# A change to a kernel

A Trainium2 kernel in raw Bass. Each change is traced through the code before it is run; then its result is given, and at the end why.

## The inputs

From the reference program:

~~~python
D_MODEL = 1024
BATCH = 1
SEQ = 512
DEPTH = 1
DEC_BATCH = 1
DEC_SEQ = 256
PAST_LEN = 128
SSM_EXPAND = 2
D_INNER = SSM_EXPAND * D_MODEL
SSM_HEAD_DIM = 64
SSM_HEADS = D_INNER // SSM_HEAD_DIM
SSM_GROUPS = 8
HEADS_PER_GROUP = SSM_HEADS // SSM_GROUPS
D_STATE = 128
CONV_K = 5
CHUNK = 128
CONV_CH = D_INNER + 2 * SSM_GROUPS * D_STATE
DT_MIN = 1e-3
DT_MAX = 1e-1
POOL_WIDTH = D_MODEL
POOL_WINDOWS = (2, 4, 8, 16)
POOL_GROUPS = len(POOL_WINDOWS)
POOL_GROUP_DIM = POOL_WIDTH // POOL_GROUPS
N_EXPERTS = 16
CAPACITY_FACTOR = 2
EXPERT_FF = 2816
EPS = 1e-6
IN_COLS = D_INNER + CONV_CH + 2 * SSM_HEADS + POOL_WIDTH + 2 * D_MODEL
kernel_name = "hybrid_ssd_pool_ec_encoder"
~~~

The reference program's inputs, by name, type and shape:

~~~text
x_prompt: float32 [1, 512, 1024]
x_sample: float32 [1, 256, 1024]
norm_mix_w: float32 [1, 1024]
w_in: float32 [1, 1024, 9280]
conv_w: float32 [1, 5, 4096]
conv_b: float32 [1, 4096]
dt_bias_f: float32 [1, 32]
dt_bias_b: float32 [1, 32]
a_log_f: float32 [1, 32]
a_log_b: float32 [1, 32]
d_skip: float32 [1, 32]
ssm_norm_w: float32 [1, 2048]
w_ssm_out: float32 [1, 2048, 1024]
w_pool: float32 [1, 4, 256, 256]
pool_scale: float32 [1, 1024]
w_o: float32 [1, 1024, 1024]
norm_ffn_w: float32 [1, 1024]
w_router: float32 [1, 1024, 16]
w_gate: float32 [1, 16, 1024, 2816]
w_up: float32 [1, 16, 1024, 2816]
w_down: float32 [1, 16, 2816, 1024]
norm_final_w: float32 [1024]
~~~

## The kernel

This version passes the check below. Parts that the changes do not touch are left out, as marked.

~~~python
from contextlib import ExitStack
import concourse.bass as bass
from concourse import mybir
F32 = mybir.dt.float32
F32R = mybir.dt.float32r
I32 = mybir.dt.int32
ALU = mybir.AluOpType
ACT = mybir.ActivationFunctionType
AX_X = mybir.AxisListType.X
SP, Pool, Activation, PE, DVE = (mybir.EngineType.SP, mybir.EngineType.Pool, mybir.EngineType.Activation,
                                 mybir.EngineType.PE, mybir.EngineType.DVE)
P = 128
D = 1024
KD = D // P
SEQS = (512, 256)
T = sum(SEQS)
NT = T // P
NTP = SEQS[0] // P
# ... lines 19 to 28 left out
WINDOWS = (2, 4, 8, 16)
PB = 8
POOL_IN = PB + SEQS[0] + 2 * PB + SEQS[1] + PB
E = 16
CAPS = tuple(2 * s // E for s in SEQS)
SLOTS = sum(CAPS)
FT = 2816 // P
UNITS = (2,) * 5 + (1,) + (2,) * 5 + (1,)
NU = len(UNITS)
RAW = 3
UT = max(UNITS)
TURN_AT = 5
UW = UT * P * (2 * KD + KD)
# ... lines 42 to 58 left out
    return nc.Fori(first, end, engines=[engine], hint_back_edge=True)
# ... lines 60 to 66 left out
class Alloc:
# ... lines 68 to 71 left out
    def sb(self, name, shape, dt=F32):
        return self.ctx.enter_context(self.nc.sbuf_tensor(name, shape, dt))
    def ps(self, name, shape):
        return self.ctx.enter_context(self.nc.psum_tensor(name, shape, F32))
# ... lines 76 to 80 left out
    def sems(self, *names):
        return [self.sem(n) for n in names]
def prepare(nc, A, cst, h_hi, h_lo, head_tab, acs):
    with ExitStack() as ctx:
# ... lines 85 to 108 left out
        m_x = a.sems(*[f"m_x{c}" for c in range(NT)])
        m_xT, m_small, m_const, m_acs = a.sems("m_xT", "m_small", "m_const", "m_acs")
        s_ssq, s_rstd, s_diag, s_bc, s_hT = a.sems("s_ssq", "s_rstd", "s_diag", "s_bc", "s_hT")
        s_dt, s_dve, s_act, s_cum, s_cumT, s_copy = a.sems("s_dt", "s_dve", "s_act", "s_cum", "s_cumT", "s_copy")
        s_hh = a.sem("s_hh")
        s_neg, s_absv, s_ones, s_dA, s_de = a.sems("s_neg", "s_absv", "s_ones", "s_dA", "s_de")
# ... lines 115 to 122 left out
        def _(sp):
# ... lines 124 to 133 left out
        def _(pool):
# ... lines 135 to 142 left out
        def _(act):
# ... lines 144 to 156 left out
            for k in range(KD):
                act.wait_ge(s_hT, k + 1)
                act.activation(h_hi[:, k, :], hT[:, k, :], ACT.Copy).then_inc(s_hh, 1)
            act.wait_ge(s_absv, 1)
            act.activation(e[:], e[:], ACT.Exp).then_inc(s_act, 1)
            for d, src in enumerate((p_bc, p_T)):
                act.wait_ge(s_cumT, d + 1)
                act.activation(acT[:, d].rearrange("r c l -> r (c l)"), src[0:G * H, 0:T], ACT.Copy).then_inc(s_copy, 1)
# ... lines 165 to 169 left out
        def _(pe):
# ... lines 171 to 193 left out
        def _(dve):
# ... lines 195 to 243 left out
def mixer(nc, A, cst, h_hi, h_lo, head_tab, acs, ys):
    with ExitStack() as ctx:
# ... lines 246 to 252 left out
        raw = a.sb("w_raw", [P, 2, KD * P])
# ... lines 254 to 282 left out
        m_par, s_ysp, s_wh, s_wl = a.sems("m_par", "s_ysp", "s_wh", "s_wl")
        s_raw = a.sems("s_raw0", "s_raw1")
        s_bc = a.sems(*[f"s_bc{i}" for i in range(DEC)])
        s_zero, s_go, s_hpar, s_cpar = a.sems("s_zero", "s_go", "s_hpar", "s_cpar")
        s_proj, s_pad, s_tap, s_conv, s_tanh, s_u = a.sems("s_proj", "s_pad", "s_tap", "s_conv", "s_tanh", "s_u")
        s_zt, s_zs = a.sems("s_zt", "s_zs")
        s_tr, s_xb, s_cbm, s_ct, s_xdt = a.sems("s_tr", "s_xb", "s_cbm", "s_ct", "s_xdt")
        s_ust, s_stm, s_st = a.sems("s_ust", "s_stm", "s_st")
        s_seg, s_exp, s_m, s_y = a.sems("s_seg", "s_exp", "s_m", "s_y")
        s_ycs, s_yc, s_yz = a.sems("s_ycs", "s_yc", "s_yz")
        s_sq, s_rs, s_yn, s_yt, s_yte = a.sems("s_sq", "s_rs", "s_yn", "s_yt", "s_yte")
        def is0(g):
            return isinstance(g, int) and g == 0
        def unit(g, m, half):
            return ((wx_hi, wx_lo) if m < 4 else (wz_hi, wz_lo))[half][:, m % 2, :]
        block = ctx.enter_context(nc.Block())
        @block.sync
        def _(sp):
            sp.dma_start(conv_tab[:], A["conv_tab"]).then_inc(m_par, 16)
            sp.dma_start(skip_tab[:], A["d_skip"]).then_inc(m_par, 16)
            def load(g, m):
                if not (is0(g) and m < 2):
                    sp.wait_ge(s_wl, 6 * g + (m - 1))
                src = A["w_x"][bass.ds(g, 1), m].rearrange("g p n -> p (g n)")
                sp.dma_start(raw[:, m % 2], src).then_inc(s_raw[m % 2], 16)
# ... lines 308 to 313 left out
        def _(pool):
            def load_bc(gs, c):
                if not (is0(gs) and c < DEC):
                    pool.wait_ge(s_y, 6 * gs + (c - DEC + 1))
                pool.dma_start(dec[:, c % DEC].rearrange("p d h l -> p (d h) l"),
                               acs[bass.ds(gs * 2 * H, 2 * H), c * P:(c + 1) * P].partition_broadcast(P))\
                    .then_inc(s_bc[c % DEC], 16)
            def ssd(gs):
# ... lines 322 to 327 left out
                for lo, hi in ((0, NTP), (NTP, NT)):
                    col = chunk_col(lo)
                    ins = pool.tensor_copy(ct[:, lo:hi, :].rearrange("p c n -> p (c n)"),
                                           u[:, 3, col:col + (hi - lo) * P])
# ... lines 332 to 357 left out
        def _(act):
            def high(g, m):
                act.wait_ge(s_raw[m % 2], 48 * g + 16 * (m // 2 + 1))
                if not is0(g) or m in (2, 3):
                    act.wait_ge(s_proj, 6 * g + (m - 3 if m < 2 else m - 1 if m < 4 else 0))
                act.activation(unit(g, m, 0), raw[:, m % 2], ACT.Copy).then_inc(s_wh, 1)
            def to_pad(g, j):
# ... lines 365 to 367 left out
                act.activation(pad[:, j % 2, 2:2 + SEQS[0]], pp[j % 2][:, 0:SEQS[0]], ACT.Copy)
                act.activation(pad[:, j % 2, 6 + SEQS[0]:6 + T], pp[j % 2][:, SEQS[0]:T], ACT.Copy)\
# ... lines 370 to 375 left out
            def tanh_z(g, j):
                lo, hi = (0, NTP) if j == 4 else (NTP, NT)
                act.wait_ge(s_proj, 6 * g + (j + 1))
                if not is0(g):
                    act.wait_ge(s_yz, 6 * g + (hi - NT))
                act.activation(zs[:, lo:hi, :].rearrange("p c w -> p (c w)"), pp[j % 2][:, 0:(hi - lo) * GW],
                               ACT.Tanh, scale=0.5).then_inc(s_zt, 1)
            def rows(gs, c):
# ... lines 384 to 387 left out
                act.activation(xtok[:, c, :], ptr[:, 0:2, :].rearrange("p a b -> p (a b)"), ACT.Copy)
                act.activation(btok[:, c, :], ptr[:, 2, :], ACT.Copy).then_inc(s_xb, 1)
# ... lines 390 to 407 left out
            def y_out(gy, c):
# ... lines 409 to 411 left out
                act.activation(yt[:, :, c * P:(c + 1) * P], pyt.rearrange("p (i n) -> p i n", i=2), ACT.Copy)\
                   .then_inc(s_yte, 1)
                if c == NT - 1:
                    act.wait_ge(s_yte, 6 * gy + NT)
                    act.dma_start(ys[bass.ds(gy, 1)].rearrange("o p i t -> p (o i) t"), yt[:]).then_inc(s_ysp, 16)
# ... lines 417 to 480 left out
        def _(pe):
            def project(g, n):
                j, part = divmod(n, 3) if n < 12 else ((4, n - 12) if n < 16 else (5, n - 16))
                last = part == (2, 2, 2, 2, 3, 1)[j]
                if part == 0:
# ... lines 486 to 489 left out
                    pe.wait_ge(s_wl, 6 * g + min(j + 1, 5) + (j >= 4))
# ... lines 491 to 581 left out
        def _(dve):
            def low(g, m):
                dve.wait_ge(s_wh, 6 * g + (m + 1))
                dve.tensor_tensor(unit(g, m, 1), raw[:, m % 2], unit(g, m, 0).bitcast(F32), ALU.subtract)\
                   .then_inc(s_wl, 1)
# ... lines 587 to 607 left out
            def gate(g, j):
                lo, hi = (0, NTP) if j == 4 else (NTP, NT)
                dve.wait_ge(s_zt, 2 * g + (j - 3))
                flat = zs[:, lo:hi, :].rearrange("p c w -> p (c w)")
                dve.scalar_tensor_tensor(out=flat, in0=flat, scalar=1.0, in1=pp[j % 2][:, 0:(hi - lo) * GW],
                                         op0=ALU.add, op1=ALU.mult).then_inc(s_zs, 1)
            def conv_params(g):
                if not is0(g):
                    dve.wait_ge(s_conv, 4 * g)
                dve.tensor_scalar(conv_par[:].unsqueeze(1), conv_tab[:, bass.ds(g, 1), :], 0.5, None, ALU.mult)\
                   .then_inc(s_cpar, 1)
                dve.wait_ge(s_cpar, g + 1)
            def head_params(gs):
# ... lines 621 to 623 left out
                dve.tensor_copy(skip[:].unsqueeze(1), skip_tab[:, bass.ds(gs, 1), :])
                dve.tensor_copy(head_par[:].rearrange("p k c x -> p (k c x)").unsqueeze(1),
                                head_tab[:].rearrange("p g k c x -> p g (k c x)")[:, bass.ds(gs, 1), :])\
# ... lines 627 to 655 left out
            N_YCS = sum(2 + (c in FWD_STATE) + (c in BWD_STATE) - 1 for c in range(NT))
# ... lines 657 to 746 left out
def ssm_out(nc, A, ys, ya):
    with ExitStack() as ctx:
# ... lines 749 to 751 left out
        raw = a.sb("ws_raw", [P, 2, KD * P])
# ... lines 753 to 755 left out
        m_nw, s_yh, s_yl, s_wh, s_wl, s_use, s_ev = a.sems(
            "o_nw", "o_yh", "o_yl", "o_wh", "o_wl", "o_use", "o_ev")
        s_y = a.sems("o_y0", "o_y1")
        s_raw = a.sems("o_raw0", "o_raw1")
        block = ctx.enter_context(nc.Block())
        @block.gpsimd
        def _(pool):
# ... lines 763 to 767 left out
        def _(sp):
            sp.dma_start(nw[:], A["ssm_norm"]).then_inc(m_nw, 16)
            with loop(nc, SP, 0, KD) as i:
                for half in range(2):
                    sp.wait_ge(s_wl, 2 * i + (half + 1))
                    src = A["w_s"][bass.ds(2 * i + half, 1)].rearrange("u p n -> p (u n)")
                    sp.dma_start(raw[:, half], src).then_inc(s_raw[half], 16)
        @block.scalar
        def _(act):
            def high(i):
                for half in range(2):
                    act.wait_ge(s_raw[half], 16 * i + 16)
                    act.wait_ge(s_use, 2 * i + (half + 1))
                    act.activation(w_hi[:, half], raw[:, half], ACT.Copy).then_inc(s_wh, 1)
            def tile(i, s, last=False):
# ... lines 783 to 785 left out
                act.activation(ya[:, bass.ds(i, 1), :].rearrange("p o t -> p (o t)"), po[s][:, 0:T], ACT.Copy)\
# ... lines 787 to 790 left out
            for g in range(G):
                act.wait_ge(s_y[g % 2], 16 * (g // 2 + 1))
                for i in range(2):
                    act.activation(y_hi[:, 2 * g + i, :], y_raw[:, g % 2, i, :], ACT.Copy,
# ... lines 795 to 801 left out
        def _(dve):
            def low(i):
                for half in range(2):
                    dve.wait_ge(s_wh, 2 * i + (half + 1))
                    dve.tensor_tensor(w_lo[:, half], raw[:, half], w_hi[:, half].bitcast(F32), ALU.subtract)\
                       .then_inc(s_wl, 1)
            dve.sem_inc(s_wl, 2)
# ... lines 809 to 819 left out
        def _(pe):
            pe.sem_inc(s_use, 2)
            with loop(nc, PE, 0, KD // 2) as it:
                for s in range(2):
                    i = 2 * it + s
                    pe.wait_ge(s_ev, i + 1)
                    for half in range(2):
                        pe.wait_ge(s_wl, 2 * i + (half + 3))
                        for k in range(KD):
                            kk = half * KD + k
                            pe.wait_ge(s_yl, kk + 1)
                            for n0, n1 in ((0, SEQS[0]), (SEQS[0], T)):
                                for j, (w, y) in enumerate(three(w_hi, w_lo, y_hi, y_lo)):
                                    mm = pe.matmul(po[s][:, n0:n1], w[:, half, k * P:(k + 1) * P], y[:, kk, n0:n1],
                                                   start=(kk == 0 and j == 0), stop=(kk == 2 * KD - 1 and j == 2))
                        mm.then_inc(s_use, 1)
def gates(nc, A, h_hi, h_lo, ya, m_hi, m_lo):
    with ExitStack() as ctx:
        a = Alloc(nc, ctx)
        raw = a.sb("wg_raw", [P, 2, KD * P])
# ... lines 840 to 849 left out
        m_ps, m_ic = a.sems("q_ps", "q_ic")
        s_raw = a.sems("q_raw0", "q_raw1")
        s_wh, s_wl, s_mm, s_ev, s_zero, s_win, s_cnt, s_pool, s_ph, s_pl = a.sems(
            "q_wh", "q_wl", "q_mm", "q_ev", "q_zero", "q_win", "q_cnt", "q_pool", "q_ph", "q_pl")
        s_half, s_ga, s_gb, s_m, s_mh, s_ml = a.sems("q_half", "q_ga", "q_gb", "q_m", "q_mh", "q_ml")
# ... lines 855 to 857 left out
        MAP = 5
# ... lines 859 to 866 left out
        def _(sp):
            sp.dma_start(pscale[:], A["pool_scale"]).then_inc(m_ps, 16)
            for m in range(TOTAL):
                q, j = divmod(m, NUN)
                if m >= 2:
                    sp.wait_ge(s_wl, m - 1)
                src = A["w_p"][q] if j == MAP else A["w_g"][q, j if j < MAP else j - 1]
                sp.dma_start(raw[:, m % 2, 0:width(m)], src).then_inc(s_raw[m % 2], 16)
# ... lines 875 to 879 left out
        def _(pe):
# ... lines 881 to 892 left out
            for q in range(NQ):
                for kind, i in ORDER:
                    pe.wait_ge(s_wl, m + 1)
# ... lines 896 to 905 left out
        def _(act):
            def high(m):
                if m >= TOTAL:
                    return
                act.wait_ge(s_raw[m % 2], 16 * (m // 2 + 1))
                if m >= 2:
                    act.wait_ge(s_mm, products(m - 2))
                act.activation(w_hi[:, m % 2, 0:width(m)], raw[:, m % 2, 0:width(m)], ACT.Copy).then_inc(s_wh, 1)
            def take(q, kind, i):
                n = 8 * q + ORDER.index((kind, i))
                act.wait_ge(s_mm, n + 1)
                src = pq[n % 4]
                if kind == U:
                    act.activation(up[:, i, PB:PB + SEQS[0]], src[:, 0:SEQS[0]], ACT.Copy)
                    ins = act.activation(up[:, i, 3 * PB + SEQS[0]:3 * PB + T], src[:, SEQS[0]:T], ACT.Copy)
                elif kind == MX:
                    ins = act.activation(mx[:, i, :], src[:, 0:T], ACT.Copy, scale=pscale[:, 2 * q + i:2 * q + i + 1])
                else:
                    ins = act.activation(tg[:, i, :], src[:, 0:T], ACT.Tanh, scale=0.5)
                ins.then_inc(s_ev, 1)
            def result(q):
                act.wait_ge(s_m, q + 1)
                act.activation(m_hi[:, 2 * q:2 * q + 2, :], mx[:], ACT.Copy).then_inc(s_mh, 1)
# ... lines 929 to 932 left out
            for q in range(NQ):
# ... lines 934 to 947 left out
                act.activation(pl_hi[:], pooled[:], ACT.Copy).then_inc(s_ph, 1)
# ... lines 949 to 961 left out
        def _(pool):
            pool.memset(up[:], 0.0).then_inc(s_zero, 1)
            done = 0
            for q in range(NQ):
# ... lines 966 to 968 left out
                src, length = up, POOL_IN
                for s in range(q + 1):
# ... lines 971 to 975 left out
                    pool.tensor_tensor(dst[:, :, 0:length], src[:, :, 0:length], src[:, :, shift:shift + length],
                                       ALU.add).then_inc(s_win, 1)
                    done += 1
                    src = dst
        @block.vector
        def _(dve):
            def low(m):
                if m >= TOTAL:
                    return
                dve.wait_ge(s_wh, m + 1)
                dve.tensor_tensor(w_lo[:, m % 2, 0:width(m)], raw[:, m % 2, 0:width(m)],
                                  w_hi[:, m % 2, 0:width(m)].bitcast(F32), ALU.subtract).then_inc(s_wl, 1)
            def pool_in(q):
# ... lines 989 to 992 left out
                src, half = win[q % 2], WINDOWS[q] // 2
                parts = ((0, SEQS[0], PB), (SEQS[0], T, 3 * PB))
                for lo, hi, border in parts:
                    n = hi - lo
                    ins = dve.tensor_tensor(pooled[:, :, lo:hi], src[:, :, lo + border - half:lo + border - half + n],
                                            icnt[:, lo:hi].unsqueeze(1).to_broadcast([P, 2, n]), ALU.mult)
                ins.then_inc(s_cnt, 1)
                dve.wait_ge(s_cnt, q + 1)
                for lo, hi, border in parts:
                    ins = dve.tensor_tensor(pooled[:, :, lo:hi], pooled[:, :, lo:hi],
                                            up[:, :, lo + border:hi + border], ALU.subtract)
# ... lines 1004 to 1042 left out
def residual(nc, A, cst, h_hi, h_lo, ya, m_hi, m_lo, h2, xa, prob):
    with ExitStack() as ctx:
# ... lines 1045 to 1065 left out
        m_c, s_woh, s_wol = a.sems("m_c", "r_woh", "r_wol")
        s_wo = a.sems(*[f"r_wo{k}" for k in range(KD)])
        s_x = a.sems("r_x0", "r_x1")
        s_xa = a.sems("r_xa0", "r_xa1")
        s_h2 = a.sems("r_h20", "r_h21")
        s_o, s_x2, s_sq, s_rs, s_h, s_t, s_ht, s_l, s_mx, s_e, s_den = a.sems(
# ... lines 1072 to 1074 left out
        def _(sp):
# ... lines 1076 to 1091 left out
        def _(pe):
# ... lines 1093 to 1125 left out
        def _(act):
# ... lines 1127 to 1129 left out
            for k in range(KD):
                act.wait_ge(s_wo[k], 16)
                act.activation(wo_hi[k], wo_raw[:, k], ACT.Copy).then_inc(s_woh, 1)
            for t in range(NT):
# ... lines 1134 to 1137 left out
                if t:
                    act.wait_ge(s_t, t)
                    if t > 2:
                        act.wait_ge(s_l, t - 2)
                    act.activation(hhT[:, (t - 1) % 2].rearrange("p k n -> p (k n)"), p_t[:], ACT.Copy)\
                       .then_inc(s_ht, 1)
            act.wait_ge(s_t, NT)
            act.wait_ge(s_l, NT - 2)
            act.activation(hhT[:, (NT - 1) % 2].rearrange("p k n -> p (k n)"), p_t[:], ACT.Copy).then_inc(s_ht, 1)
            act.wait_ge(s_mx, NT)
            for t in range(NT):
                softmax_exp(t)
        @block.gpsimd
        def _(pool):
            for t in range(NT):
                pool.wait_ge(s_sq, t + 1)
                rs = Steps(pool, s_rs, 2 * t)
                rs(pool.tensor_scalar(ssq[:, t:t + 1], ssq[:, t:t + 1], 1.0 / D, EPS, ALU.mult, ALU.add))
                rs(pool.tensor_tensor(rstd[:, t:t + 1], ssq[:, t:t + 1], neg_half[:, 0:1], ALU.pow))
        @block.vector
        def _(dve):
            def norm(t):
                dve.wait_ge(s_rs, 2 * t + 2)
                if t >= 2:
                    dve.wait_ge(s_t, t - 1)
                    dve.wait_ge(s_h2[t % 2], 16 * (t // 2))
                dve.scalar_tensor_tensor(out=hh[:, t % 2, :], in0=x2[:, t % 2, :], scalar=rstd[:, t:t + 1],
                                         in1=nffn[:], op0=ALU.mult, op1=ALU.mult).then_inc(s_h, 1)
            for k in range(KD):
                dve.wait_ge(s_woh, k + 1)
                dve.tensor_tensor(wo_lo[k], wo_raw[:, k], wo_hi[k].bitcast(F32), ALU.subtract)\
                   .then_inc(s_wol, 1)
            dve.wait_ge(m_c, 32)
            for t in range(NT):
                dve.wait_ge(s_x[t % 2], 16 * (t // 2 + 1))
                dve.wait_ge(s_o, t + 1)
                if t >= 2:
                    dve.wait_ge(s_xa[t % 2], 16 * (t // 2))
                    dve.wait_ge(s_sq, t - 1)
                    dve.wait_ge(s_h, t - 1)
                dve.tensor_tensor(x2[:, t % 2, :], p_o[t % 2][:], xin[:, t % 2, :], ALU.add).then_inc(s_x2, 1)
                norm(t)
            dve.wait_ge(s_l, NT)
            for t in range(NT):
                dve.tensor_reduce(mxl[:, t:t + 1], p_l[:, t * E:(t + 1) * E], AX_X, ALU.max, negate=True)\
                   .then_inc(s_mx, 1)
            dve.wait_ge(s_e, NT)
# ... lines 1185 to 1195 stand in the diff
        ident = cst[0]
        ROWS = 32 + E
        pblk = a.sb("pblk", [P, NTP, ROWS])
        pt = a.sb("pt", [ROWS, SEQS[0]])
        work = a.sb("work", [ROWS, SEQS[0]])
        tops = a.sb("tops", [ROWS, CAPS[0] // 8, 8])
        thr, cap, above = (a.sb(n, [ROWS, 1]) for n in ("thr", "cap", "above"))
        gt, eq, rank, one = (a.sb(n, [ROWS, SEQS[0]]) for n in ("gt", "eq", "rank", "one"))
        posT = a.sb("posT", [P, NTP, ROWS])
        slot1 = a.sb("slot1", [P, CAPS[0]])
        tokid = a.sb("tokid", [P, NT])
        oh_p = a.sb("oh_p", [P, NTP, E, CAPS[0]])
        oh_s = a.sb("oh_s", [P, NT - NTP, E, CAPS[1]])
        pairs = a.sb("pairs", [P, NT, E, 2])
        p_s = a.ps("c_ps", [P, 512])
        p_t = a.ps("c_pt_", [P, 512])
        p_l = a.ps("c_pl", [P, 512])
        m_c, s_c, s_pb, s_pt, s_ch, s_pos, s_posT, s_oh, s_ia, s_init = a.sems(
            "c_m", "c_c", "c_pb", "c_pt", "c_ch", "c_pos", "c_posT", "c_oh", "c_ia", "c_init")
        block = ctx.enter_context(nc.Block())
        @block.sync
        def _(sp):
# ... lines 1218 to 1224 stand in the diff
            for b in range(NTP):
                mm = pe.transpose(p_s[0:ROWS, b * P:(b + 1) * P], pblk[:, b, :], ident[:])
            mm.then_inc(s_pt, 1)
            pe.wait_ge(s_pos, 1)
            for b in range(NTP):
                mm = pe.transpose(p_t[:, b * ROWS:(b + 1) * ROWS], rank[:, b * P:(b + 1) * P], ident[0:ROWS, 0:ROWS])
            mm.then_inc(s_posT, 1)
            pe.wait_ge(s_oh, 1)
            for e in range(E):
                for b in range(NTP):
                    pe.matmul(p_l[0:CAPS[0], 2 * e:2 * e + 2], oh_p[:, b, e, :], pairs[:, b, e, :],
                              start=(b == 0), stop=(b == NTP - 1))
                for b in range(NT - NTP):
                    mm = pe.matmul(p_l[CAPS[0]:SLOTS, 2 * e:2 * e + 2], oh_s[:, b, e, :], pairs[:, NTP + b, e, :],
                                   start=(b == 0), stop=(b == NT - NTP - 1))
            mm.then_inc(s_ia, 1)
        @block.gpsimd
        def _(pool):
            pool.memset(one[:], 1.0)
            pool.memset(pblk[:], -1.0)
            pool.memset(thr[:], 0.0)
            pool.memset(cap[:], float(CAPS[1])).then_inc(s_init, 1)
            pool.wait_ge(s_init, 1)
            pool.memset(cap[0:32], float(CAPS[0])).then_inc(s_init, 1)
        @block.vector
        def _(dve):
            ch = Steps(dve, s_ch)
            dve.wait_ge(m_c, 32)
            dve.wait_ge(s_init, 2)
            dve.tensor_copy(pblk[:, :, 0:E], prob[:, 0:NTP, :])
            dve.tensor_copy(pblk[:, 0:NT - NTP, 32:ROWS], prob[:, NTP:NT, :]).then_inc(s_pb, 1)
            dve.tensor_copy(pairs[:, :, :, 0], tokid[:].unsqueeze(2).to_broadcast([P, NT, E]))
            dve.tensor_copy(pairs[:, :, :, 1], prob[:])
            dve.wait_ge(s_pt, 1)
            ch(dve.tensor_copy(pt[:], p_s[0:ROWS, :]))
            ch(dve.tensor_copy(work[:], pt[:]))
            for r in range(CAPS[0] // 8):
                ch(dve.max(tops[:, r, :], work[:]))
                if r < CAPS[0] // 8 - 1:
                    ch(dve.match_replace(work[:], tops[:, r, :], work[:], -2.0))
            dve.tensor_copy(thr[0:E, :], tops[0:E, CAPS[0] // 8 - 1, 7:8])
            ch(dve.tensor_copy(thr[32:ROWS, :], tops[32:ROWS, CAPS[1] // 8 - 1, 7:8]))
            ch(dve.tensor_scalar(gt[:], pt[:], thr[:], 0.0, ALU.is_gt, ALU.add, accum_out=above[:]))
            ch(dve.tensor_scalar(eq[:], pt[:], thr[:], None, ALU.is_equal))
# ... lines 1269 to 1271 left out
                                        op0=ALU.is_le, op1=ALU.mult))
            ch(dve.tensor_tensor(gt[:], gt[:], eq[:], ALU.add))
            ch(dve.tensor_tensor_scan(work[:], one[:], gt[:], 0.0, ALU.mult, ALU.add))
            dve.tensor_tensor(rank[:], work[:], gt[:], ALU.mult).then_inc(s_pos, 1)
            dve.wait_ge(s_posT, 1)
            ch(dve.tensor_copy(posT[:].rearrange("p b r -> p (b r)"), p_t[:, 0:NTP * ROWS]))
            for b in range(NTP):
                dve.tensor_tensor(oh_p[:, b], posT[:, b, 0:E].unsqueeze(2).to_broadcast([P, E, CAPS[0]]),
                                  slot1[:].unsqueeze(1).to_broadcast([P, E, CAPS[0]]), ALU.is_equal)
            for b in range(NT - NTP):
                ins = dve.tensor_tensor(oh_s[:, b], posT[:, b, 32:ROWS].unsqueeze(2).to_broadcast([P, E, CAPS[1]]),
                                        slot1[:, 0:CAPS[1]].unsqueeze(1).to_broadcast([P, E, CAPS[1]]), ALU.is_equal)
            ins.then_inc(s_oh, 1)
            dve.wait_ge(s_ia, 1)
            got = p_l[0:SLOTS, 0:2 * E].rearrange("p (e k) -> p e k", k=2)
            dve.tensor_copy(idx[:, 0:E], got[:, :, 0])
            dve.tensor_copy(idx[:, E:E + 1], got[:, 0:1, 0])
            dve.tensor_copy(aff[:], got[:, :, 1]).then_inc(s_c, 1)
            dve.wait_ge(s_c, 1)
def experts(nc, A, cst, raw, s_raw, h2, xa, idx, aff):
    with ExitStack() as ctx:
        a = Alloc(nc, ctx)
        ident = cst[0]
        wh = a.sb("wh", [P, 2, UW], F32R)
        wl = a.sb("wl", [P, 2, UW], F32R)
        idx_g = a.sb("idx_g", [SLOTS, 1], I32)
        idx_s = a.sb("idx_s", [SLOTS, 1], I32)
        aff_c = a.sb("aff_c", [SLOTS, 1])
        xe = a.sb("xe", [SLOTS, D])
        xh = a.sb("xh", [P, 2, KD * SLOTS], F32R)
        xl = a.sb("xl", [P, 2, KD * SLOTS], F32R)
        tg = a.sb("tg", [SLOTS, 2, UT * P])
        hid = a.sb("hid", [SLOTS, 2, UT * P])
        hh = a.sb("hid_hi", [P, 2, UT * SLOTS], F32R)
        hl = a.sb("hid_lo", [P, 2, UT * SLOTS], F32R)
        ye = a.sb("ye", [SLOTS, D])
        p_gu = [a.ps(f"p_gu{i}", [P, 512]) for i in range(2)]
        p_h = [a.ps(f"p_h{i}", [P, 512]) for i in range(2)]
        p_x = a.ps("p_x", [P, 1024])
        p_y = a.ps("p_y", [P, 1024])
        s_wh, s_wl, s_gu, s_dn, s_hid, s_t, s_hl, s_xl, s_ye, s_free = a.sems(
            "e_wh", "e_wl", "e_gu", "e_dn", "e_hid", "e_t", "e_hl", "e_xl", "e_ye", "e_free")
        s_tg, s_sg, s_hh, s_ig, s_is, s_g, s_xt, s_xh, s_sc, s_aff = a.sems(
            "e_tg", "e_sg", "e_hh", "e_ig", "e_is", "e_g", "e_xt", "e_xh", "e_sc", "e_aff")
# ... lines 1316 to 1324 stand in the diff
        def following(e, u):
            return (e + 1, 0) if u == NU - 1 else (e, u + 1)
        block = ctx.enter_context(nc.Block())
        @block.sync
# ... lines 1329 to 1337 stand in the diff
                for u in range(NU):
                    load(e, u)
        @block.gpsimd
        def _(pool):
            def gather(e):
                pool.tensor_copy(idx_g[:], idx[:, bass.ds(e, 1)]).then_inc(s_ig, 1)
                pool.wait_ge(s_ig, e + 1)
                pool.sem_inc(s_go, 1)
                pool.indirect_dma_start(xe[:], None, h2, bass.IndirectOffsetOnAxis(ap=idx_g[:, 0:1], axis=0))\
                    .then_inc(s_g, 16)
            def scatter(e):
                pool.tensor_copy(idx_s[:], idx[:, bass.ds(e, 1)]).then_inc(s_is, 1)
                pool.wait_ge(s_is, e + 1)
                pool.wait_ge(s_ye, e + 2)
                pool.sem_inc(s_go, 1)
                pool.indirect_dma_start(xa, bass.IndirectOffsetOnAxis(ap=idx_s[:, 0:1], axis=0), ye[:], None,
                                        compute_op=ALU.add).then_inc(s_sc, 16)
                pool.wait_ge(s_sc, 16 * e + 16)
                pool.sem_inc(s_free, 1)
            pool.sem_inc(s_free, 1)
            gather(0)
            pool.wait_ge(s_xt, 1)
            gather(1)
            with loop(nc, Pool, 0, E - 2) as e:
                pool.wait_ge(s_xt, e + 2)
                gather(e + 2)
                scatter(e)
            scatter(E - 2)
            scatter(E - 1)
            pool.wait_ge(s_g, 16 * E)
        @block.scalar
# ... lines 1369 to 1376 stand in the diff
                lo, hi, at = pieces(UNITS[u])[k]
                act.activation(wh[:, u % 2, at:at + hi - lo], raw[:, u % RAW, lo:hi], ACT.Copy).then_inc(s_wh, 1)
            def tokens(e, side):
                act.wait_ge(s_xt, e + 1)
                act.activation(tiles(xh[:, side, :]), turned, ACT.Copy).then_inc(s_xh, 1)
            def result(e):
                act.wait_ge(s_ye, e + 1)
                act.activation(aff_c[:], aff[:, bass.ds(e, 1)], ACT.Copy).then_inc(s_aff, 1)
                act.wait_ge(s_aff, e + 1)
                act.wait_ge(s_dn, NU * e + (NU + 2))
                act.wait_ge(s_free, e + 1)
                act.activation(ye[:], p_y[0:SLOTS, :], ACT.Copy, scale=aff_c[:]).then_inc(s_ye, 1)
            def unit(e, u, ahead=None, done=None):
                n = NU * e + u
                nt = UNITS[u]
                if ahead:
                    high(*ahead, 0)
                    high(*ahead, 1)
                act.wait_ge(s_gu, n + 3)
                act.wait_ge(s_hid, n + 1)
                act.activation(tg[:, u % 2, 0:nt * P], p_gu[u % 2][0:SLOTS, 0:nt * P], ACT.Tanh, scale=0.5)\
                   .then_inc(s_tg, 1)
                if ahead:
                    high(*ahead, 2)
                if done is not None:
                    result(done)
                act.wait_ge(s_t, n + 3)
                act.wait_ge(s_dn, n + 1)
                act.activation(hh[:, u % 2, 0:nt * SLOTS], p_h[u % 2][:, 0:nt * SLOTS], ACT.Copy)\
                   .then_inc(s_hh, 1)
            def expert(e, side, last):
                for u in range(1, NU):
                    unit(e, u, None if last and u == NU - 1 else following(e, u))
                    if u == TURN_AT and not last:
                        tokens(e + 1, 1 - side)
                if last:
                    result(e)
                else:
                    unit(e + 1, 0, following(e + 1, 0), done=e)
            act.sem_inc(s_ye, 1)
            act.sem_inc(s_wh, W0)
            tokens(0, 0)
            for k in range(3):
                high(0, 0, k)
            unit(0, 0, following(0, 0))
            with loop(nc, Activation, 0, E // 2 - 1) as pair:
                expert(2 * pair, 0, False)
                expert(2 * pair + 1, 1, False)
            expert(E - 2, 0, False)
            expert(E - 1, 1, True)
        @block.vector
        def _(dve):
            def low(e, u, k):
                lo, hi, at = pieces(UNITS[u])[k]
                to = slice(at, at + hi - lo)
                dve.wait_ge(s_wh, 3 * (NU * e + u) + (W0 + k + 1))
                dve.tensor_tensor(wl[:, u % 2, to], raw[:, u % RAW, lo:hi], wh[:, u % 2, to].bitcast(F32),
                                  ALU.subtract).then_inc(s_wl, 1)
            def tokens(e, side):
                dve.wait_ge(s_xh, e + 1)
                dve.tensor_tensor(tiles(xl[:, side, :]), turned, tiles(xh[:, side, :].bitcast(F32)),
                                  ALU.subtract).then_inc(s_xl, 1)
            def unit(e, u, ahead=None):
                n = NU * e + u
                nt = UNITS[u]
                w = nt * P
                if ahead:
                    low(*ahead, 0)
                    low(*ahead, 1)
                dve.wait_ge(s_tg, n + 1)
                dve.scalar_tensor_tensor(out=tg[:, u % 2, 0:w], in0=tg[:, u % 2, 0:w], scalar=1.0,
                                         in1=p_gu[u % 2][0:SLOTS, 0:w], op0=ALU.add, op1=ALU.mult)\
                   .then_inc(s_sg, 1)
                dve.wait_ge(s_sg, n + 1)
                dve.wait_ge(s_t, n + 1)
                dve.scalar_tensor_tensor(out=hid[:, u % 2, 0:w], in0=tg[:, u % 2, 0:w], scalar=0.5,
                                         in1=p_gu[u % 2][0:SLOTS, w:2 * w], op0=ALU.mult, op1=ALU.mult)\
                   .then_inc(s_hid, 1)
                if ahead:
                    low(*ahead, 2)
                dve.wait_ge(s_hh, n + 1)
                dve.tensor_tensor(hl[:, u % 2, 0:nt * SLOTS], p_h[u % 2][:, 0:nt * SLOTS],
                                  hh[:, u % 2, 0:nt * SLOTS].bitcast(F32), ALU.subtract).then_inc(s_hl, 1)
            def expert(e, side, last):
                for u in range(1, NU):
                    unit(e, u, None if last and u == NU - 1 else following(e, u))
                    if u == TURN_AT and not last:
                        tokens(e + 1, 1 - side)
                if not last:
                    unit(e + 1, 0, following(e + 1, 0))
            dve.sem_inc(s_wl, W0)
            dve.sem_inc(s_hid, 2)
            dve.sem_inc(s_hl, 2)
            dve.sem_inc(s_xl, 1)
            tokens(0, 0)
            for k in range(3):
                low(0, 0, k)
            unit(0, 0, following(0, 0))
            with loop(nc, DVE, 0, E // 2 - 1) as pair:
                expert(2 * pair, 0, False)
                expert(2 * pair + 1, 1, False)
            expert(E - 2, 0, False)
            expert(E - 1, 1, True)
        @block.tensor
        def _(pe):
            def gate_up(e, u, side, half):
                n = NU * e + u
                pe.wait_ge(s_wl, 3 * n + (W0 + half + 1))
                if half == 0:
# ... lines 1486 to 1488 left out
                w = 2 * UNITS[u] * P
                for k in range(half * KD // 2, (half + 1) * KD // 2):
                    for i, (xx, ww) in enumerate(((xh, wh), (xl, wh), (xh, wl))):
# ... lines 1492 to 1494 left out
                if half == 1:
                    mm.then_inc(s_gu, 1)
            def turn(e, u):
                n = NU * e + u
                pe.wait_ge(s_hid, n + 3)
                pe.wait_ge(s_hl, n + 1)
                for i in range(UNITS[u]):
# ... lines 1502 to 1504 left out
            def down(e, u):
                n = NU * e + u
                nt = UNITS[u]
# ... lines 1508 to 1510 left out
                pe.wait_ge(s_wl, 3 * n + (W0 + 3))
                for i in range(nt):
                    for half in range(2):
                        for j, (hx, ww) in enumerate(((hh, wh), (hl, wh), (hh, wl))):
                            c0 = DOWN + i * D + half * 512
                            mm = pe.matmul(p_y[0:SLOTS, half * 512:(half + 1) * 512],
                                           hx[:, u % 2, i * SLOTS:(i + 1) * SLOTS], ww[:, u % 2, c0:c0 + 512],
                                           start=(u == 0 and i == 0 and j == 0),
                                           stop=(u == NU - 1 and i == nt - 1 and j == 2))
# ... lines 1520 to 1527 left out
            def expert(e, side, last):
                for u in range(NU):
                    ahead = None if last and u == NU - 1 else following(e, u)
                    to = 1 - side if u == NU - 1 else side
                    if ahead:
                        gate_up(*ahead, to, 0)
                    turn(e, u)
                    if ahead:
                        gate_up(*ahead, to, 1)
# ... lines 1537 to 1550 left out
def final(nc, A, cst, xa, outs):
    with ExitStack() as ctx:
# ... lines 1553 to 1555 left out
        o = a.sb("of", [P, NT, D])
# ... lines 1557 to 1560 left out
        s_x = a.sems(*[f"f_x{t}" for t in range(NT)])
        s_n, s_sq, s_rs, s_o, s_out = a.sems("f_n", "f_sq", "f_rs", "f_o", "f_out")
        block = ctx.enter_context(nc.Block())
        @block.sync
        def _(sp):
# ... lines 1566 to 1573 left out
        @block.scalar
        def _(act):
            for t in range(NT):
                act.wait_ge(s_x[t], 16)
                if t:
                    act.wait_ge(s_sq, t)
                act.activation(sq[:], x[:, t, :], ACT.Square, accum_out=ssq[:, t:t + 1]).then_inc(s_sq, 1)
        @block.gpsimd
        def _(pool):
            for t in range(NT):
                pool.wait_ge(s_sq, t + 1)
                rs = Steps(pool, s_rs, 2 * t)
                rs(pool.tensor_scalar(ssq[:, t:t + 1], ssq[:, t:t + 1], 1.0 / D, EPS, ALU.mult, ALU.add))
                rs(pool.tensor_tensor(rstd[:, t:t + 1], ssq[:, t:t + 1], neg_half[:, 0:1], ALU.pow))
        @block.vector
        def _(dve):
            dve.wait_ge(s_n, 16)
            for t in range(NT):
                dve.wait_ge(s_x[t], 16)
                dve.wait_ge(s_rs, 2 * t + 2)
                dve.scalar_tensor_tensor(out=o[:, t, :], in0=x[:, t, :], scalar=rstd[:, t:t + 1], in1=nfin[:],
                                         op0=ALU.mult, op1=ALU.mult).then_inc(s_o, 1)
def build(nc, A, outs):
    acs = nc.dram_tensor("acs", (G * 2 * H, T), F32).ap()
    ys = nc.dram_tensor("ys", (G, P, 2, T), F32).ap()
    h2 = nc.dram_tensor("h2", (T, D), F32).ap()
    xa = nc.dram_tensor("xa", (T, D), F32).ap()
    with ExitStack() as ctx:
        a = Alloc(nc, ctx)
        cst = [a.sb(n, [P, P]) for n in ("ident", "tri_f", "tri_b", "ones")] + [a.sb("neg_half", [P, NT])]
        idx = a.sb("idx", [SLOTS, E + 1], I32)
        aff = a.sb("aff", [SLOTS, E])
        prob = a.sb("prob", [P, NT, E])
        with ExitStack() as front:
            f = Alloc(nc, front)
            h_hi, h_lo = (f.sb(n, [P, KD, T], F32R) for n in ("h_hi", "h_lo"))
            with ExitStack() as ssd:
                head_tab = Alloc(nc, ssd).sb("head_tab", [P, G, 5, NT, 2 * H])
                prepare(nc, A, cst, h_hi, h_lo, head_tab, acs)
                mixer(nc, A, cst, h_hi, h_lo, head_tab, acs, ys)
            ya = f.sb("ya", [P, KD, T])
            ssm_out(nc, A, ys, ya)
            m_hi, m_lo = (f.sb(n, [P, KD, T], F32R) for n in ("m_hi", "m_lo"))
            gates(nc, A, h_hi, h_lo, ya, m_hi, m_lo)
            residual(nc, A, cst, h_hi, h_lo, ya, m_hi, m_lo, h2, xa, prob)
# ... lines 1619 to 1625 stand in the diff
def kernel(**inputs):
    import numpy as np
    import concourse.bacc as _bacc
    from concourse import mybir as _mybir
    from concourse.bass_utils import run_bass_kernel_spmd as _run
    w = {k: np.asarray(v) for k, v in inputs.items()}
    x = np.concatenate([w["x_prompt"][0], w["x_sample"][0]])
    w_in = w["w_in"][0].reshape(KD, P, -1).transpose(1, 0, 2)
    di = G * GW
    o_x, o_B, o_C = di, 2 * di, 2 * di + G * P
    o_dt = o_C + G * P
    o_u, o_ga, o_gb = o_dt + NH, o_dt + NH + D, o_dt + NH + 2 * D
    z = w_in[:, :, :di].reshape(P, KD, G, GW)
    xs = w_in[:, :, o_x:o_B].reshape(P, KD, G, 2, P)
    b = w_in[:, :, o_B:o_C].reshape(P, KD, G, 1, P)
    c = w_in[:, :, o_C:o_dt].reshape(P, KD, G, 1, P)
    dtw = w_in[:, :, o_dt:o_u].reshape(P, KD, 2, G, H)
    pool_in = [w_in[:, :, o:o + D].reshape(P, KD, NQ, 2, P) for o in (o_u, o_ga, o_gb)]
    def by_head(f, bk):
        return np.stack([f, bk]).reshape(2, G, H).transpose(1, 0, 2).reshape(NH)
    taps = np.concatenate([w["conv_w"][0], w["conv_b"]])
    def tiles(a, off, n):
        return a[:, off:off + G * n * P].reshape(-1, G, n, P)
    cx, cb, cc = tiles(taps, 0, 2), tiles(taps, di, 1), tiles(taps, di + G * P, 1)
    conv_tab = np.concatenate([cx, cb, cc], axis=2).transpose(3, 1, 2, 0).reshape(P, G, -1)
    nw = w["ssm_norm_w"][0].reshape(G, 2, P).transpose(2, 0, 1)
    skip = np.broadcast_to(w["d_skip"][0].reshape(1, G, H), (P, G, H))
    gate = w["w_gate"][0].reshape(E, KD, P, FT, P)
    up = w["w_up"][0].reshape(E, KD, P, FT, P)
    down = w["w_down"][0].reshape(E, FT, P, D)
    w_e = np.empty((E, P * FT * P * 3 * KD), np.float32)
    t0 = at = 0
    for nt in UNITS:
        gu = np.stack([gate[:, :, :, t0:t0 + nt], up[:, :, :, t0:t0 + nt]], axis=3)
        gu = gu.transpose(0, 2, 1, 3, 4, 5).reshape(E, P, -1)
        dn = down[:, t0:t0 + nt].transpose(0, 2, 1, 3).reshape(E, P, -1)
        unit = np.concatenate([gu, dn], axis=2).reshape(E, -1)
        w_e[:, at:at + unit.shape[1]] = unit
        at += unit.shape[1]
        t0 += nt
    tri = np.tri(P, dtype=np.float32)
    counts = []
    for win in WINDOWS:
        for s in SEQS:
            pos = np.arange(s)
            n = np.clip(pos + win - win // 2, 0, s) - np.clip(pos - win // 2, 0, s)
            counts.append(1.0 / n)
    arrays = {
        "x": x.reshape(NT, P, D),
        "xT": x.T.reshape(KD, P, T).transpose(1, 0, 2),
        "norm_mix": w["norm_mix_w"][0].reshape(KD, P).T,
        "w_dt": dtw.transpose(0, 1, 3, 2, 4).reshape(P, KD, NH),
        "dt_bias": by_head(w["dt_bias_f"][0], w["dt_bias_b"][0]),
        "a_log": by_head(w["a_log_f"][0], w["a_log_b"][0]),
        "w_x": np.concatenate([np.concatenate([xs, b, c], axis=3).transpose(2, 3, 0, 1, 4).reshape(G, 4, P, -1),
                               z.reshape(P, 2, KD // 2, G, GW).transpose(3, 1, 0, 2, 4).reshape(G, 2, P, -1)],
                              axis=1),
        "conv_tab": conv_tab,
        "d_skip": skip,
        "ssm_norm": nw.reshape(P, 2 * G),
        "w_g": np.concatenate(pool_in, axis=3).transpose(2, 3, 0, 1, 4).reshape(NQ, 6, P, -1),
        "w_s": w["w_ssm_out"][0].reshape(2, KD, P, KD, P).transpose(3, 0, 2, 1, 4).reshape(2 * KD, P, -1),
        "w_p": w["w_pool"][0].reshape(NQ, 2, P, 2 * P).transpose(0, 2, 1, 3).reshape(NQ, P, -1),
        "pool_scale": w["pool_scale"][0].reshape(KD, P).T,
        "w_o": w["w_o"][0].reshape(KD, P, D),
        "norm_ffn": w["norm_ffn_w"][0],
        "w_router": w["w_router"][0].reshape(KD, P, E).transpose(1, 0, 2),
        "w_e": w_e,
        "norm_final": w["norm_final_w"],
        "ident": np.eye(P, dtype=np.float32),
        "tri_f": tri.T,
        "tri_b": tri,
        "icnt": np.concatenate(counts).reshape(NQ, T).astype(np.float32),
        "slot1": np.arange(1, CAPS[0] + 1, dtype=np.float32),
        "tokid": np.arange(T, dtype=np.float32).reshape(NT, P).T,
    }
    nc = _bacc.Bacc("TRN2", target_bir_lowering=False, num_devices=1)
    arrays = {f"in_{k}": np.ascontiguousarray(v) for k, v in arrays.items()}
    A = {k[3:]: nc.dram_tensor(k, v.shape, _mybir.dt.from_np(v.dtype), kind="ExternalInput").ap()
         for k, v in arrays.items()}
    outs = [nc.dram_tensor(f"out_{i}", (1, s, D), F32, kind="ExternalOutput").ap() for i, s in enumerate(SEQS)]
    build(nc, A, outs)
    r = _run(nc, [arrays], core_ids=[0])
    return tuple(r.results[0][f"out_{i}"] for i in range(len(SEQS)))
~~~

## The check

Each version is built for the chip and then run in the instruction-level simulator with its race detector on. The run must end, and the outputs must be finite and agree with the reference within bounds. A version can fail by a data race, a semaphore race, a deadlock, NaN or inf, wrong values, a read of memory that it has not written, or a refusal by the build. The simulator fills memory that was never written with NaN and refuses most reads of bytes that still belong to an earlier tile. The race detector takes semaphore waits and drains, with what follows from them, as order. Queue order serves between TensorE's matmuls and transposes, except in the row-tile case below; on another engine it does not order a compute instruction's write after an earlier compute instruction's read, whatever the distance. It also counts as data races, when nothing orders them, two engines on one PSUM bank and 32-partition quadrant, reads included; two matmuls from different row tiles of one tiling mode into one bank and quadrant; and two Pool instructions in which different Q7 cores both read or both write the same 16 partitions, the cores being counted from each operand's start partition. A wait on an engine's compute instruction covers its earlier compute instructions. Most reads of SBUF or PSUM bytes last written under another tensor's name are refused, padding included.

## Change 1, to the kernel above

~~~diff
--- before.py
+++ after.py
@@ -1185,11 +1185,15 @@
             dve.reciprocal(den[:], den[:]).then_inc(s_den, 1)
             dve.wait_ge(s_den, 1)
             dve.tensor_tensor(prob[:], prob[:], den[:].unsqueeze(2).to_broadcast([P, NT, E]), ALU.mult)
-def load_unit(sp, A, raw, s_raw, e, u):
+def pieces(nt):
+    gu, dn = nt * P * 2 * KD, nt * P * KD
+    return ((0, gu // 2, 0), (gu // 2, gu, gu // 2), (gu, gu + dn, UT * P * 2 * KD))
+def load_piece(sp, A, raw, s_raw, e, u, k):
     w = UNITS[u] * P * 3 * KD
     at = sum(UNITS[:u]) * P * 3 * KD * P
-    src = A["w_e"][bass.ds(e, 1), at:at + w * P].rearrange("e (p n) -> p (e n)", p=P)
-    sp.dma_start(raw[:, u % RAW, 0:w], src).then_inc(s_raw[u % RAW], 16)
+    lo, hi, _ = pieces(UNITS[u])[k]
+    src = A["w_e"][bass.ds(e, 1), at:at + w * P].rearrange("e (p n) -> e p n", p=P)[:, :, lo:hi]
+    sp.dma_start(raw[:, u % RAW, lo:hi], src.rearrange("e p n -> p (e n)")).then_inc(s_raw[u % RAW][k], 16)
 def choose(nc, A, cst, prob, raw, s_raw, idx, aff):
     with ExitStack() as ctx:
         a = Alloc(nc, ctx)
@@ -1218,7 +1222,8 @@
             sp.dma_start(slot1[:], A["slot1"].partition_broadcast(P)).then_inc(m_c, 16)
             sp.dma_start(tokid[:], A["tokid"]).then_inc(m_c, 16)
             for u in range(RAW):
-                load_unit(sp, A, raw, s_raw, 0, u)
+                for k in range(3):
+                    load_piece(sp, A, raw, s_raw, 0, u, k)
         @block.tensor
         def _(pe):
             pe.wait_ge(s_pb, 1)
@@ -1316,9 +1321,6 @@
         s_go = a.sem("e_go")
         W0 = 3 * RAW
         DOWN = UT * P * 2 * KD
-        def pieces(nt):
-            gu, dn = nt * P * 2 * KD, nt * P * KD
-            return ((0, gu // 2, 0), (gu // 2, gu, gu // 2), (gu, gu + dn, DOWN))
         def tiles(ap):
             return ap.rearrange("p (k s) -> p k s", k=KD)
         turned = p_x[:].rearrange("p (k s) -> p k s", k=KD)[:, :, 0:SLOTS]
@@ -1329,9 +1331,10 @@
         def _(sp):
             def load(e, u):
                 n = NU * e + u
-                sp.wait_ge(s_wh, 3 * n + 3)
-                sp.wait_ge(s_wl, 3 * n + 3)
-                load_unit(sp, A, raw, s_raw, e, u)
+                for k in range(3):
+                    sp.wait_ge(s_wh, 3 * n + k + 1)
+                    sp.wait_ge(s_wl, 3 * n + k + 1)
+                    load_piece(sp, A, raw, s_raw, e, u, k)
             for u in range(RAW, NU):
                 load(0, u)
             with loop(nc, SP, 1, E) as e:
@@ -1369,8 +1372,8 @@
         def _(act):
             def high(e, u, k):
                 n = NU * e + u
+                act.wait_ge(s_raw[u % RAW][k], (16 * NU // RAW) * e + 16 * (u // RAW + 1))
                 if k == 0:
-                    act.wait_ge(s_raw[u % RAW], (16 * NU // RAW) * e + 16 * (u // RAW + 1))
                     act.wait_ge(s_gu, n + 1)
                 if k == 2:
                     act.wait_ge(s_dn, n + 1)
@@ -1619,7 +1622,7 @@
         with ExitStack() as late:
             l = Alloc(nc, late)
             raw = l.sb("raw", [P, RAW, UW])
-            s_raw = l.sems(*[f"e_raw{i}" for i in range(RAW)])
+            s_raw = [l.sems(*[f"e_raw{i}_{k}" for k in range(3)]) for i in range(RAW)]
             choose(nc, A, cst, prob, raw, s_raw, idx, aff)
             experts(nc, A, cst, raw, s_raw, h2, xa, idx, aff)
         final(nc, A, cst, xa, outs)
~~~

### Trace

1. The diff, hunk by hunk.
 - Hunk 1: `pieces` moves to module level. `load_unit` becomes `load_piece`, which sends columns `lo:hi` of one unit into `raw[:, u % RAW, lo:hi]` and increments `s_raw[u % RAW][k]`.
 - Hunk 2: `choose` issues nine loads (units 0 to 2, k 0 to 2) instead of three.
 - Hunk 3: the local `pieces` in `experts` goes. `DOWN` stays.
 - Hunk 4: the SP `load(e, u)` waits per piece on `s_wh` and `s_wl` at `3 * n + k + 1` instead of once at `3 * n + 3`.
 - Hunk 5: `high` waits on `s_raw[u % RAW][k]` for every k, instead of once at k == 0.
 - Hunk 6: `s_raw` becomes three lists of three semaphores.

2. Numbers for `pieces`. P = 128, KD = 8, UT = 2, so UW = 6144.
 - nt = 2: gu = 4096 and dn = 2048, giving (0, 2048, 0), (2048, 4096, 2048), (4096, 6144, 4096).
 - nt = 1: gu = 2048 and dn = 1024, giving (0, 1024, 0), (1024, 2048, 1024), (2048, 3072, 4096).
 The old third offset was `DOWN` = `UT * P * 2 * KD` = 4096, the same value. Both `high` and `low` call `pieces(UNITS[u])[k]` and still resolve to the module name. The move changes nothing.

3. Source pattern. The slice `at:at + w * P` is viewed as e, p, n with row length w, then n is cut to `lo:hi`, then `"e p n -> p (e n)"` merges e of size 1 with n. Is the merge legal when the strides of e and n do not chain? The removed line merged a size-1 e with n across p in the same manner, and a size-1 dimension adds no address. Shapes: [128, hi-lo] on both sides. Partition rows hold gu then dn at the same columns as before, so column lo of the row lands at column lo of the slot. Each run is at least 1024 fp32, and 128 partitions give 8 rows per DMA engine, far below the descriptor limit. The transfer is legal and carries the right bytes.

4. Semaphore counts for `s_raw[slot][k]`. Slot 0 serves u = 0, 3, 6, 9, one DMA of 16 per unit per k. The wait is `(16 * 12 // 3) * e + 16 * (u // 3 + 1)` = 64e + 16(u // 3 + 1). For e = 0 and u = 0 that is 16; u = 9 gives 64; e = 1 and u = 0 gives 80, the fifth DMA. For e = 15 and u = 11 it is 960 + 64 = 1024, the 64th. All match.
 Can two DMAs in flight share one of these semaphores? The DMA of unit n piece k is issued after `s_wh >= 3n + k + 1`, which is 9 + 3(n - 3) + k + 1, so `high` of unit n-3 piece k is done, and that `high` had already waited for its full count. The previous DMA on that semaphore has landed. No semaphore race here. Nine semaphores instead of three, beside 21 in `experts`, stay below the 256 on the core, of which some are reserved.

5. Deadlock question. Load of unit 3, k = 0 needs `s_wh >= 10` and `s_wl >= 10`: `act.sem_inc(s_wh, W0)` gives 9 and `high(0, 0, 0)` makes 10, likewise for `low`. `high(0, 0, 0)` needs only `s_raw[0][0] >= 16`, issued in `choose`. For k = 2, 3n + 3 = 12 needs all pieces of unit 0, exactly the old threshold. Each new threshold is at or below the old one and pieces are consumed in k order, so SP cannot block later than before. No cycle is added.

6. `low` has no wait on `s_raw`. It waits `s_wh >= 3n + 9 + k + 1`, so `high` of the same piece is done, and that followed the piece's DMA wait. The read of `raw[:, u % RAW, lo:hi]` by DVE is covered after the write.

7. Reuse of the slot: does the wait for piece k of unit n-3 cover every column that piece k of unit n overwrites? Between two units of nt = 2 the ranges are identical. Example: unit 3 piece 0 writes 0:2048 of slot 0 after unit 0 piece 0 (0:2048) was read by both. Closed for slots 0 and 1, whose units 0, 3, 6, 9 and 1, 4, 7, 10 all have nt = 2.

8. Slot 2 holds u = 2, 5, 8, 11 with nt = 2, 1, 2, 1.
 - Unit 5 over unit 2: piece 0 writes 0:1024, inside the released 0:2048. Piece 1 writes 1024:2048, also released. Piece 2 writes 2048:3072, inside unit 2's piece 1, released earlier. Closed.
 - Unit 8 over unit 5: n = 8, k = 0. SP waits `s_wh >= 25` and `s_wl >= 25`. Unit 5 piece 0 takes each counter to 9 + 15 + 1 = 25. The DMA then writes columns 0:2048. Unit 5 piece 1 lives in 1024:2048, and its `high` and `low` bring the counters to 26. Nothing waited for 26.
 - k = 1 waits 26 and writes 2048:4096, while unit 5 piece 2 lives in 2048:3072 and is released only at 27.

9. Does some other edge order `high(0, 5, 1)` before that DMA? ACT issues `high(*ahead, 0)` and `high(*ahead, 1)` in sequence; the second waits for `s_raw[2][1] >= 32` and increments afterwards. The SP wait at 25 is met by the first alone. `s_wl >= 25` comes from `low(0, 5, 0)`, whose wait is `s_wh >= 25`; it does not include `high(0, 5, 1)` or `low(0, 5, 1)`. Earlier SP waits, in load(0, 7), reach only 24. `high(0, 5, 1)`, at k = 1, has no further wait. So SP can write 1024:2048 before ACT and DVE have read unit 5's second half of gate/up weights. Even the earlier DMA of unit 5 piece 1 into those columns is unordered with the new write, since only `high(0, 5, 1)` waits for its semaphore and the Trainium skill states that two DMAs on one queue are not ordered in completion.

10. The third piece of the 1-to-2 case: k = 2 of unit 8 writes 4096:6144 after 27, past everything unit 5 uses; unit 2's bytes there were released at 18. Clean. The same overlap recurs for unit 11 (nt = 1) followed by unit 2 (nt = 2) of the next expert: n = 14, k = 0 waits 43 and writes 0:2048, while unit 11 piece 1 is released at 9 + 33 + 2 = 44. The `loop(nc, SP, 1, E)` body hits it in every expert.

11. Weighing. Source pattern, semaphore counts, shared increments, deadlock and the DVE read all close. The slot-2 overlap does not: the per-piece release assumes equal piece ranges, while a two-tile unit follows a one-tile unit. The pair is unordered on every schedule, so the race detector should report it at unit 8 of expert 0. Wrong weights would follow only if the DMA actually lands early, so they rank lower. Forecast: a data race on `raw[:, 2, 1024:2048]` between the SP DMA and the ACT or DVE reads (or the unit 5 DMA write).

Verdict before the run: it fails with a data race (chance of passing: 4 in 100).

### Result

The version failed with a data race.

~~~text
RaceCondition: Single-core race (core 0)
WRITE(raw) without proper synchronization with prior op READ(raw) which is DVE instruction #1056, but this WRITE is only synchronized with DVE instructions through #1055. The current op is SDMA packets on HWDGE queue of SP (qSPDynamicHW) engines 0,1,2,3,4,5,6,7,8,9,10,11,12,13,14,15 (#164 on engine 0).
Prior Instruction I-8573 : DVE TensorTensor wait:S[e_wh]>=R[DVE_tmp_8570] out=[dt.float32r@wl_set+7168:[[12288, 128], [1, 1024]]] in=[dt.float32@raw_set+13312:[[18432, 128], [1, 1024]], dt.float32@wh_set+7168:[[12288, 128], [1, 1024]]] op=AluOpType.subtract  update:S[e_wl]++1
Current Instruction I-7143 :  SP DMACopy wait:S[e_wl]>=25 out=[dt.float32@raw_set+12288:[[18432, 128], [1, 2048]]] in=[dt.float32@in_w_e_set+5898240:[[6144, 128], [1, 2048]]] queue=qSPDynamicHW mode=Copy oob_is_err=True cce_op=AluOpType.bypass single_packet=False ant_dge_precooked=True  update:S[e_raw2_0]+=16
~~~

## Trying a fix

Steps 8 to 10 found it: I-7143 (`e_wl>=25`, `e_raw2_0`) is unit 8 piece 0; I-8573 reads unit 5 piece 1 at 13312 = 12288 + 1024, DVE #1056 against #1055. Where the slot's previous unit is smaller, each wait must cover one further piece, up to the third.

~~~diff
--- before.py
+++ after.py
@@ -1332,7 +1332,9 @@
             def load(e, u):
                 n = NU * e + u
+                grows = UNITS[u - RAW] < UNITS[u]
                 for k in range(3):
-                    sp.wait_ge(s_wh, 3 * n + k + 1)
-                    sp.wait_ge(s_wl, 3 * n + k + 1)
+                    freed = min(k + 1 + grows, 3)
+                    sp.wait_ge(s_wh, 3 * n + freed)
+                    sp.wait_ge(s_wl, 3 * n + freed)
                     load_piece(sp, A, raw, s_raw, e, u, k)
             for u in range(RAW, NU):
~~~

Units 8 and 2 now wait for two, three and three pieces, which covers 0:2048 and 2048:4096 over the one-tile unit. For units 0 to 2 the negative index reaches units 9 to 11, the right predecessors, since RAW divides NU. Shrinking units write only columns already released. No threshold exceeds the old `3 * n + 3`, so no deadlock is added. The main risk is a second race hidden in left-out lines, which looks small. Chance of passing: 93 in 100.

The patched version passed the check.

The pass confirms that the later waits remove the reported race and bring no fault the check sees; it was not run on a chip. The patch cures the fault and adds no more order than the overlapping columns need. It gives up part of the overlap: where a two-tile unit follows a one-tile unit, the loads of pieces 1 and 2 both wait for the third piece. The printed code shows no other place to mend.

## Why change 1 failed

A wait orders only what it counts and what is ordered before that. A wait for the same piece number therefore protects a slot only where the new piece writes no column that a later piece of the previous unit still holds. A smaller unit over a larger one keeps to this, and a larger unit over a smaller one does not. The rule comes from the message and the code. The earlier kernel waited `3 * n + 3` before the whole unit, so all of unit n-3 had been read. A chip could be harmed too: the Trainium skill describes engines synchronised only by semaphores, so late readers would take unit 8's weights. Whether timing exposes it is not run.

The trace in hindsight. The forecast was right. Step 8 decided it, with step 9 ruling out another edge. Step 8's "Nothing waited for 26" is true of the DMA of piece 0, of which it speaks. Elsewhere `load` waits 26 before piece 1, and PE's `gate_up(0, 5, side, 1)` waits `s_wl` at 3·5 + 9 + 2 = 26. Neither wait orders the DMA of piece 0. Step 5's "needs only `s_raw[0][0] >= 16`" is false: at k == 0 `high` also waits for `s_gu` at n + 1 = 1, and `tokens(0, 0)` before it on ACT waits for `s_xt`. Both waits stood in the earlier kernel too, so the step's conclusion that no cycle is added is unharmed.

The other counts recount correctly: 1024 at the last `s_raw` wait, 24 in `load(0, 7)`, 43 against 44 for unit 11. The further overlaps (unit 8 piece 1 at 26 against unit 5 piece 2 at 27, and unit 11 to the next expert's unit 2) follow from the code but are not in the message. The patched version orders them: unit 8 waits 26, 27 and 27, and unit 2 of the next expert waits 44, 45 and 45.

To carry over. When one wait for a whole buffer is split into a wait per piece, compare the column ranges of each new piece with the pieces of the slot's previous occupant. Do this especially where the units differ in size, because equal piece numbers then need not mean equal bytes.
